# Splitting the GpSimd output stage of the expert phase over more weight steps: context merge, gating, scatter-add and buffer release

A Trainium2 kernel in raw Bass, reviewed for correctness before it was run.

## The reference

~~~python
import jax, jax.numpy as jnp
from jax import lax
import numpy as np
D_MODEL = 1024
BATCH = 1
SEQ = 256
DEPTH = 1
DEC_BATCH = 1
DEC_SEQ = 1024
PAST_LEN = 512
GRID_W = 64
D_MIX = D_MODEL
D_FOURIER = D_MIX // 2
N_FOURIER_GROUPS = 4
FOURIER_GROUP_W = D_FOURIER // N_FOURIER_GROUPS
D_RET = D_MIX - D_FOURIER
N_RET_HEADS = 4
HEAD_DIM = D_RET // N_RET_HEADS
CHUNK = 128
N_EXPERTS = 16
EC_CAPACITY_FACTOR = 2
D_EXPERT_FF = 2816
ROPE_BASE = 10000.0
EPS = 1e-6
D_IN_PROJ = D_FOURIER + 5 * D_RET
LOG_GAMMA_FWD = np.log(1.0 - 2.0 ** (-5.0 - np.arange(N_RET_HEADS))).astype(np.float32)
LOG_GAMMA_BWD = np.log(1.0 - 2.0 ** (-5.5 - np.arange(N_RET_HEADS))).astype(np.float32)
kernel_name = "hybrid_fnet_retention_ec_moe_diffusion_step"
def rmsnorm(x, g):
    xf = x.astype(jnp.float32)
    r = lax.rsqrt(jnp.mean(xf * xf, axis=-1, keepdims=True) + EPS)
    return (xf * r).astype(x.dtype) * g
def fourier_mix(u, w_fmix):
    b, n, _ = u.shape
    ug = u.reshape(b, n, N_FOURIER_GROUPS, FOURIER_GROUP_W).astype(jnp.float32)
    f = jnp.fft.fft2(ug, axes=(1, 3), norm="ortho").real.astype(u.dtype)
    y = jnp.einsum('bngw,gwv->bngv', f, w_fmix)
    return y.reshape(b, n, D_FOURIER)
def _rotate(t, ang):
    p = ang.shape[-1]
    cos = jnp.cos(ang)[None, :, None, :]
    sin = jnp.sin(ang)[None, :, None, :]
    t1, t2 = t[..., :p], t[..., p:]
    return jnp.concatenate([t1 * cos - t2 * sin, t1 * sin + t2 * cos], axis=-1)
def axial_rope(t):
    n = t.shape[1]
    rows_n = n // GRID_W
    row = jnp.repeat(jnp.arange(rows_n, dtype=jnp.float32), GRID_W)
    col = jnp.tile(jnp.arange(GRID_W, dtype=jnp.float32), rows_n)
    half = HEAD_DIM // 2
    n_pairs = half // 2
    freqs = ROPE_BASE ** (-jnp.arange(n_pairs, dtype=jnp.float32) / n_pairs)
    tr = _rotate(t[..., :half], row[:, None] * freqs[None, :])
    tc = _rotate(t[..., half:], col[:, None] * freqs[None, :])
    return jnp.concatenate([tr, tc], axis=-1)
def chunk_retention(q, k, v, log_gamma, s0):
    b, h, n, dh = q.shape
    nc = n // CHUNK
    lg = jnp.asarray(log_gamma)
    i = jnp.arange(CHUNK, dtype=jnp.float32)
    diff = i[:, None] - i[None, :]
    dmat = jnp.where(diff[None] >= 0, jnp.exp(lg[:, None, None] * jnp.maximum(diff, 0.0)[None]), 0.0)
    q_dec = jnp.exp(lg[:, None] * (i[None, :] + 1.0))
    k_dec = jnp.exp(lg[:, None] * (CHUNK - 1.0 - i[None, :]))
    s_dec = jnp.exp(lg * CHUNK)
    def split(t):
        return t.reshape(b, h, nc, CHUNK, dh).transpose(2, 0, 1, 3, 4)
    def step(s, qkv):
        qc, kc, vc = qkv
        att = jnp.einsum('bhid,bhjd->bhij', qc, kc) * dmat
        o = (jnp.einsum('bhij,bhje->bhie', att, vc)
             + jnp.einsum('bhid,bhde->bhie', qc * q_dec[:, :, None], s))
        s = s * s_dec[:, None, None] + jnp.einsum('bhjd,bhje->bhde', kc * k_dec[:, :, None], vc)
        return s, o
    s_end, o = lax.scan(step, s0, (split(q), split(k), split(v)))
    o = o.transpose(1, 2, 0, 3, 4).reshape(b, h, n, dh)
    return o, s_end
def head_groupnorm(o):
    mu = jnp.mean(o, axis=-1, keepdims=True)
    var = jnp.mean(jnp.square(o - mu), axis=-1, keepdims=True)
    return (o - mu) * lax.rsqrt(var + EPS)
def retention_mixer(p, s_fwd0, s_bwd0, use_rope):
    b, n, _ = p.shape
    q, k, v, gf, gb = jnp.split(p.astype(jnp.float32), 5, axis=-1)
    q = q.reshape(b, n, N_RET_HEADS, HEAD_DIM)
    k = k.reshape(b, n, N_RET_HEADS, HEAD_DIM)
    v = v.reshape(b, n, N_RET_HEADS, HEAD_DIM)
    if use_rope:
        q = axial_rope(q)
        k = axial_rope(k)
    k = k * (HEAD_DIM ** -0.5)
    q, k, v = (t.transpose(0, 2, 1, 3) for t in (q, k, v))
    of, sf = chunk_retention(q, k, v, LOG_GAMMA_FWD, s_fwd0)
    ob, sb = chunk_retention(jnp.flip(q, 2), jnp.flip(k, 2), jnp.flip(v, 2), LOG_GAMMA_BWD, s_bwd0)
    ob = jnp.flip(ob, 2)
    of = head_groupnorm(of).transpose(0, 2, 1, 3).reshape(b, n, D_RET)
    ob = head_groupnorm(ob).transpose(0, 2, 1, 3).reshape(b, n, D_RET)
    y = jax.nn.silu(gf) * of + jax.nn.silu(gb) * ob
    return y.astype(p.dtype), sf, sb
def ec_moe(h, w_router, w_gate, w_up, w_down):
    b, n, d = h.shape
    t = b * n
    ht = h.reshape(t, d)
    aff = jax.nn.softmax(ht.astype(jnp.float32) @ w_router.astype(jnp.float32), axis=-1)
    cap = EC_CAPACITY_FACTOR * t // N_EXPERTS
    gates, idx = lax.top_k(aff.T, cap)
    xs = ht[idx]
    a = jnp.einsum('ecd,edf->ecf', xs, w_gate)
    u = jnp.einsum('ecd,edf->ecf', xs, w_up)
    y = jnp.einsum('ecf,efd->ecd', jax.nn.silu(a) * u, w_down) * gates[..., None].astype(h.dtype)
    out = jnp.zeros((t, d), h.dtype).at[idx.reshape(-1)].add(y.reshape(-1, d))
    return out.reshape(b, n, d)
def trunk_layer(x, mod, s_fwd0, s_bwd0, use_rope, norm1_g, norm2_g, w_in, w_fmix, w_out,
                w_router, w_gate, w_up, w_down):
    shift1, scale1, gate1, shift2, scale2, gate2 = jnp.split(mod, 6, axis=-1)
    h = rmsnorm(x, norm1_g) * (1.0 + scale1) + shift1
    p = h @ w_in
    yf = fourier_mix(p[..., :D_FOURIER], w_fmix)
    yr, sf, sb = retention_mixer(p[..., D_FOURIER:], s_fwd0, s_bwd0, use_rope)
    x = x + gate1 * (jnp.concatenate([yf, yr], axis=-1) @ w_out)
    h2 = rmsnorm(x, norm2_g) * (1.0 + scale2) + shift2
    x = x + gate2 * ec_moe(h2, w_router, w_gate, w_up, w_down)
    return x, sf, sb
def setup_inputs(seed: int = 0) -> dict:
    key = jax.random.key(seed)
    ks = jax.random.split(key, 20)
    f32 = jnp.float32
    nrm = lambda k, shape, s: jax.random.normal(k, shape, f32) * s
    return {
        "x_prompt": nrm(ks[0], (BATCH, SEQ, D_MODEL), 1.0),
        "x_sample": nrm(ks[1], (DEC_BATCH, DEC_SEQ, D_MODEL), 1.0),
        "state_ret": nrm(ks[2], (DEC_BATCH, DEPTH, 2, N_RET_HEADS, HEAD_DIM, HEAD_DIM), 0.5),
        "c": nrm(ks[3], (DEC_BATCH, D_MODEL), 1.0),
        "c_ctx": nrm(ks[4], (D_MODEL,), 1.0),
        "norm1_g": 1.0 + nrm(ks[5], (DEPTH, D_MODEL), 0.01),
        "norm2_g": 1.0 + nrm(ks[6], (DEPTH, D_MODEL), 0.01),
        "final_g": 1.0 + nrm(ks[7], (D_MODEL,), 0.01),
        "w_mod": nrm(ks[8], (DEPTH, D_MODEL, 6 * D_MODEL), D_MODEL ** -0.5),
        "b_mod": nrm(ks[9], (DEPTH, 6 * D_MODEL), 0.01),
        "w_in": nrm(ks[10], (DEPTH, D_MODEL, D_IN_PROJ), D_MODEL ** -0.5),
        "w_fmix": nrm(ks[11], (DEPTH, N_FOURIER_GROUPS, FOURIER_GROUP_W, FOURIER_GROUP_W), FOURIER_GROUP_W ** -0.5),
        "w_out": nrm(ks[12], (DEPTH, D_MIX, D_MODEL), D_MIX ** -0.5),
        "w_router": nrm(ks[13], (DEPTH, D_MODEL, N_EXPERTS), D_MODEL ** -0.5),
        "w_gate": nrm(ks[14], (DEPTH, N_EXPERTS, D_MODEL, D_EXPERT_FF), D_MODEL ** -0.5),
        "w_up": nrm(ks[15], (DEPTH, N_EXPERTS, D_MODEL, D_EXPERT_FF), D_MODEL ** -0.5),
        "w_down": nrm(ks[16], (DEPTH, N_EXPERTS, D_EXPERT_FF, D_MODEL), D_EXPERT_FF ** -0.5),
    }
def reference(x_prompt, x_sample, state_ret, c, c_ctx, norm1_g, norm2_g, final_g, w_mod, b_mod,
              w_in, w_fmix, w_out, w_router, w_gate, w_up, w_down):
    xp = x_prompt
    bp = x_prompt.shape[0]
    zeros_s = jnp.zeros((bp, N_RET_HEADS, HEAD_DIM, HEAD_DIM), jnp.float32)
    xs = x_sample
    ctx_states = []
    for l in range(DEPTH):
        mod_ctx = (jax.nn.silu(c_ctx) @ w_mod[l] + b_mod[l])[None, None, :]
        mod_lat = (jax.nn.silu(c) @ w_mod[l] + b_mod[l])[:, None, :]
        xp, sf, sb = trunk_layer(xp, mod_ctx, zeros_s, zeros_s, False, norm1_g[l], norm2_g[l],
                                 w_in[l], w_fmix[l], w_out[l], w_router[l], w_gate[l], w_up[l], w_down[l])
        ctx_states.append(jnp.stack([sf, sb], axis=1))
        s_f0 = state_ret[:, l, 0].astype(jnp.float32)
        s_b0 = state_ret[:, l, 1].astype(jnp.float32)
        xs, _, _ = trunk_layer(xs, mod_lat, s_f0, s_b0, True, norm1_g[l], norm2_g[l],
                               w_in[l], w_fmix[l], w_out[l], w_router[l], w_gate[l], w_up[l], w_down[l])
    y_prompt = rmsnorm(xp, final_g)
    y_sample = rmsnorm(xs, final_g)
    state_ret_new = jnp.stack(ctx_states, axis=1).astype(x_prompt.dtype)
    return (y_prompt, y_sample, state_ret_new)
_drawn_inputs = setup_inputs
def setup_inputs(seed=0):
    import zlib
    import numpy as np
    out = dict(_drawn_inputs(seed))
    spreads = {}
    factors = {'norm1_g': 4.282, 'norm2_g': 4.21, 'final_g': 5.737}
    for name, (base, spread) in spreads.items():
        noise = np.random.default_rng([zlib.crc32(name.encode()), seed]).standard_normal(out[name].shape)
        drawn = base * np.exp(spread * noise) if base else spread * noise
        out[name] = __import__('jax').numpy.asarray(drawn.astype(out[name].dtype))
    for name, factor in factors.items():
        out[name] = (out[name] * factor).astype(out[name].dtype)
    return out
~~~

## The kernel before

This version passed the check below.

Parts that the change does not touch are left out, as marked.

~~~python
import numpy as np
import concourse.bass as bass
from concourse import mybir
from contextlib import ExitStack
F32 = mybir.dt.float32
F32R = mybir.dt.float32r
I32 = mybir.dt.int32
U32 = mybir.dt.uint32
ALU = mybir.AluOpType
ACT = mybir.ActivationFunctionType
AX = mybir.AxisListType
P = 128
D = 1024
NK = D // P
N_S, N_P = 1024, 256
N = N_S + N_P
TS, TP = N_S // P, N_P // P
T = TS + TP
H = 4
DIN = 3072
E = 16
FF = 2816
CS, CP = 2 * N_S // E, 2 * N_P // E
C = CS + CP
W_STEP = 256
STEPS = FF // W_STEP
EPS = 1e-6
SCALE = P ** -0.5
# ... lines 29 to 64 left out
def build(nc, io, stop_after="G"):
    ctx = ExitStack()
    with ctx:
        def sem(name):
            sems.append(nc.alloc_semaphore(name=name))
            return sems[-1]
        sems = []
        def sb(name, shape, dt=F32, c=ctx):
            return c.enter_context(nc.sbuf_tensor(name, shape, dt))
        def ps(name, shape, c, dt=F32):
            return c.enter_context(nc.psum_tensor(name, shape, dt))
        catT = io["catT"] if "catT" in io else nc.dram_tensor("catT", [D, N], F32).ap()
        acc = io["acc"] if "acc" in io else nc.dram_tensor("acc", [N, D], F32).ap()
        xn2 = nc.dram_tensor("xn2", [N, D], F32).ap()
# ... lines 79 to 95 left out
        with ExitStack() as c:
            WR = 2
# ... lines 98 to 117 left out
            with nc.Block() as block:
# ... lines 119 to 136 left out
                def _(pe):
# ... lines 138 to 141 left out
                    for k in range(NK):
                        pe.wait_ge(a_w[k % WR], 16 * (k // WR + 1))
                        for j in range(6 * NK):
                            mm = pe.matmul(mps[:, j, :], wm[:, k % WR, j * P:(j + 1) * P], cond[:, k, :],
                                           start=(k == 0 and j == 0), stop=(k == NK - 1), skip_group_check=True)
                        mm.then_inc(a_wused, 1)
                    for n, (k, g) in enumerate(groups):
# ... lines 149 to 170 left out
                def _(gp):
                    gp.memset(nhalf[:], -0.5).then_inc(a_half, 1)
                    gp.wait_ge(a_sq, T)
                    gp.tensor_scalar(ssum[:], ssum[:], 1.0 / D, EPS, ALU.mult, ALU.add).then_inc(a_mean, 1)
                    gp.wait_ge(a_mean, 1)
                    gp.wait_ge(a_half, 1)
# ... lines 177 to 183 left out
                def _(dve):
# ... lines 185 to 187 left out
                    for t in range(T):
                        dve.tensor_scalar(x[:, t, :], x[:, t, :], rstd[:, t:t + 1], None, ALU.mult).then_inc(a_xn, 1)
                    dve.wait_ge(a_wused, NK)
                    dve.wait_ge(a_vtc, 1)
# ... lines 192 to 194 left out
                    for m in range(2):
                        gm = vecT[:, 48 + 8 * m:56 + 8 * m].unsqueeze(2).broadcast_to([P, NK, 2])
                        dve.scalar_tensor_tensor(scaleA[:, m, :, :], modT[:, 1 + 3 * m, :, :], 1.0, gm,
                                                 ALU.add, ALU.mult).then_inc(a_scale, 1)
                    dve.wait_ge(a_scale, 2)
                    for n, (k, g) in enumerate(groups):
# ... lines 201 to 205 left out
                        dve.tensor_scalar(hfull[:, n % 2, 0:b - a], tps[n % 3][:, 0:b - a],
                                          scaleA[:, 0, k, r:r + 1], modT[:, 0, k, r:r + 1],
                                          ALU.mult, ALU.add).then_inc(a_full, 1)
        with ExitStack() as c:
            NG = 4
# ... lines 211 to 214 left out
            AT = sb("AT", [P, T, 2, P], F32, c)
            qTd = sb("qTd", [P, T, 2, P], F32, c)
            S = sb("S", [P, T, 2, P], F32, c)
# ... lines 218 to 254 left out
            w_in = io["w_in"][0].rearrange("(k p) (s c) -> k p s c", p=P, s=6)
            nc.clear_and_free_semaphores([sm for sm in sems if sm.name.startswith("a_") and sm not in (a_const, *a_x)])
            state_in, state_out = io["state_ret"], io["state_out"]
            ORDER = [9, 8] + list(range(TS - 1, -1, -1))
# ... lines 259 to 262 left out
            with nc.Block() as block:
                @block.sync
                def _(sp):
# ... lines 266 to 270 left out
                    sp.sem_inc(b_finout, 32)
                    def row_tile(h, k, gates, use):
                        lo, hi = (4, 6) if gates else (1, 4)
                        sp.wait_ge(b_hi, use + 1)
                        sp.wait_ge(b_lo, use + 1)
# ... lines 276 to 284 left out
                    def body(h, last):
                        for k in range(NK):
                            row_tile(h, k, True, NK + 2 * NK * h + k)
                        for g in range(T + 4):
                            if g < NK and not last:
                                row_tile(h + 1, g, False, 2 * NK * (h + 1) + g)
                            if g == 4:
# ... lines 292 to 295 left out
                            if g >= 4:
# ... lines 297 to 300 left out
                                sp.dma_start(dst, yT[:, j % 2, :]).then_inc(b_yout[j % 2], 16)
                        if not last:
                            sp.wait_ge(b_o, T * (h + 1))
                            first_states(h + 1)
# ... lines 305 to 309 left out
                def _(pe):
# ... lines 311 to 313 left out
                    def project(t, use, w, cols):
                        for k in range(NK):
                            for a, b in ((0, 0), (0, 1), (1, 0)):
                                mm = pe.matmul(proj[use % 2][:, 0:cols], hT[a][:, k, t * P:(t + 1) * P], w[b][:, k, :],
                                               start=(k == 0 and a == b), stop=(k == NK - 1 and a == 1))
                        mm.then_inc(b_proj, 1)
                    def body(h, last):
# ... lines 321 to 349 left out
                        for g in range(T + 3):
                            if g < T:
# ... lines 352 to 367 left out
                                for d in range(2):
                                    alone = (t, d) in ((TS, 0), (T - 1, 1))
                                    mm = pe.matmul(ops[g % 2][:, d * P:(d + 1) * P], AT[:, t, d, :],
                                                   p[:, t, 2 * P:3 * P], start=True, stop=alone)
                                    if not alone:
                                        mm = pe.matmul(ops[g % 2][:, d * P:(d + 1) * P], qTd[:, t, d, :],
                                                       S[:, t, d, :], start=False, stop=True)
# ... lines 375 to 382 left out
                def _(act):
                    for sm, n in ((b_hi, NG), (b_gate, 2), (b_trc, 1), (b_yc, 1)):
                        act.sem_inc(sm, n)
                    def split_hi(h, k, gates):
                        act.wait_ge(b_raw[k % NG], 16 * (4 * h + (2 if gates else 0) + k // NG + 1))
                        dst, cols = (wg[0], 256) if gates else (wq[0], 384)
                        act.activation(dst[:, k, :], raw[:, k % NG, 0:cols], ACT.Copy).then_inc(b_hi, 1)
                    for k in range(NK):
                        split_hi(0, k, False)
                    act.wait_ge(b_tab, 5 * 16)
                    def body(h, last):
# ... lines 394 to 411 left out
                        for g in range(T + 3):
                            if g < T:
                                act.wait_ge(b_proj, 2 * T * h + T + g + 1)
                                act.wait_ge(b_zg, T * h + g + 1)
                                act.activation(p[:, ORDER[g], 0:2 * P], proj[g % 2][:, 0:2 * P],
                                               ACT.Silu).then_inc(b_gate, 1)
                            if g < NK and not last:
                                split_hi(h + 1, g, False)
                            if g >= 3:
# ... lines 421 to 426 left out
                def _(dve):
                    for sm, n in ((b_lo, NG), (b_ud, 1), (b_atm, 1), (b_z, 2)):
                        dve.sem_inc(sm, n)
                    def split_lo(h, k, gates):
                        dve.wait_ge(b_hi, NG + 2 * NK * h + (NK if gates else 0) + k + 1)
                        (w_hi, w_lo), cols = (wg, 256) if gates else (wq, 384)
                        dve.tensor_tensor(w_lo[:, k, :], raw[:, k % NG, 0:cols], w_hi[:, k, :].bitcast(F32),
                                          ALU.subtract).then_inc(b_lo, 1)
# ... lines 435 to 437 left out
                    def body(h, last):
                        sd = [sdec[:, bass.ds(h, 1), d] for d in range(2)]
                        for s in range(T + 2):
                            if s < TS:
# ... lines 442 to 444 left out
                                for a in range(2):
                                    tab = rope[:, s, a, :].unsqueeze(1).broadcast_to([P, 2, P])
                                    op = dve.tensor_tensor(rt[:, a, :, :], qk, tab, ALU.mult)
                                op.then_inc(b_rt, 1)
                            if s < NK:
                                split_lo(h, s, True)
                            if 1 <= s <= T:
# ... lines 452 to 457 left out
                                if t < TS - 1:
                                    op = dve.scalar_tensor_tensor(S[:, t + 1, 0, :], S[:, t, 0, :], sd[0], uf,
                                                                  ALU.mult, ALU.add)
                                if 1 <= t < TS:
                                    op = dve.tensor_copy(S[:, t - 1, 1, :], ub)
# ... lines 463 to 466 left out
                                if t == TS + 1:
                                    dve.scalar_tensor_tensor(fin[:, 0, :], S[:, t, 0, :], sd[0], uf, ALU.mult, ALU.add)
                                    dve.scalar_tensor_tensor(fin[:, 1, :], ub, sd[1], fin[:, 1, :],
                                                             ALU.mult, ALU.add).then_inc(b_fin, 1)
                                    op = dve.tensor_copy(S[:, t - 1, 1, :], ub)
                                op.then_inc(b_ud, 1)
                            if s >= 2:
# ... lines 474 to 476 left out
                                dve.tensor_tensor(AT[:, t, :, :], att[:, 0:P].unsqueeze(1).broadcast_to([P, 2, P]), m,
                                                  ALU.mult).then_inc(b_atm, 1)
                        dve.wait_ge(b_ud, 1 + T * h + T)
                        for n in range(TS - 1):
# ... lines 481 to 483 left out
                            dve.scalar_tensor_tensor(S[:, t - 1, 1, :], S[:, t, 1, :], sd[1], S[:, t - 1, 1, :],
                                                     ALU.mult, ALU.add).then_inc(b_sb, 1)
                        for j in range(T + 1):
                            if j < T:
# ... lines 488 to 494 left out
                                op.then_inc(b_mv, 1)
                            if j < NK and not last:
                                split_lo(h + 1, j, False)
                            if j >= 1:
# ... lines 499 to 501 left out
                                for d in range(2):
                                    op = dve.tensor_scalar(z[:, i % 2, d, :], ops[i % 2][:, d * P:(d + 1) * P],
                                                           mv[:, i % 2, d, 0:1], rs[:, i % 2, d:d + 1],
                                                           ALU.subtract, ALU.mult)
                                op.then_inc(b_z, 1)
                    heads(dve, body)
                @block.gpsimd
                def _(gp):
# ... lines 510 to 512 left out
                    def body(h, last):
                        for s in range(T + 1):
# ... lines 515 to 522 left out
                            if s >= 1:
# ... lines 524 to 526 left out
                                gp.tensor_tensor(qTd[:, t, :, :], qkT[:, t % 2, 0, :].unsqueeze(1).broadcast_to([P, 2, P]),
                                                 qd, ALU.mult).then_inc(b_qtd, 1)
                        for j in range(T + 1):
                            if j < T:
# ... lines 531 to 534 left out
                            if j >= 1:
# ... lines 536 to 538 left out
                                zi = z[:, i % 2, :, :].rearrange("p d c -> p (d c)")
                                gp.tensor_tensor(zi, zi, p[:, ORDER[i], 0:2 * P], ALU.mult).then_inc(b_zg, 1)
                                gp.wait_ge(b_zg, T + T * h + i + 1)
                                gp.wait_ge(b_yt, T * h + i + 1)
# ... lines 543 to 545 left out
        with ExitStack() as c:
            NG = 4
# ... lines 548 to 551 left out
            M = sb("M", [P, H, 2, P], F32, c)
# ... lines 553 to 556 left out
            UT = sb("UT", [P, N], F32, c)
            Ue = sb("Ue", [P, 513], F32, c)
            Uo = sb("Uo", [P, 512], F32, c)
            Z = sb("Z", [P, 6, 2, P], F32, c)
# ... lines 561 to 574 left out
            with nc.Block() as block:
# ... lines 576 to 600 left out
                def _(pe):
                    def project(g):
                        pe.wait_ge(c_hi, NG + NK * g + NK)
                        pe.wait_ge(c_lo, NG + NK * g + NK)
                        for q, (a, b) in enumerate(token_groups):
                            pe.wait_ge(c_ut, 3 * g + q + 1)
                            for k in range(NK):
                                for i, j in ((0, 0), (0, 1), (1, 0)):
                                    mm = pe.matmul(up[q][:, 0:b - a], w[i][:, k, :], hT[j][:, k, a:b],
                                                   start=(k == 0 and i == j), stop=(k == NK - 1 and i == 1))
                            mm.then_inc(c_up, 1)
                    def mix(g):
# ... lines 613 to 660 left out
                def _(act):
                    for sm, n in ((c_hi, NG), (c_ut, 3), (c_za, 1), (c_ya, 1)):
                        act.sem_inc(sm, n)
                    def split_hi(g):
                        for k in range(NK):
                            act.wait_ge(c_raw[k % NG], 16 * (2 * g + k // NG + 1))
                            if k == 0 and not isinstance(g, int):
                                act.wait_ge(c_up, 3 * g)
                            act.activation(w[0][:, k, :], raw[:, k % NG, :], ACT.Copy).then_inc(c_hi, 1)
# ... lines 670 to 737 left out
        L = sb("L", [P, T, E])
        gates = [sb("gate1", [P, 2, D]), sb("gate2", [P, 2, D])]
        with ExitStack() as c:
            NW = 2
# ... lines 742 to 780 left out
            with nc.Block() as block:
                @block.sync
                def _(sp):
# ... lines 784 to 792 left out
                    def step(n, slot):
                        if inside(n, 0):
                            if not isinstance(n, int) or n >= 2:
                                sp.wait_ge(d_x1, n - 1)
                            if isinstance(n, int) and n >= TS:
                                src = io["x_prompt"][0, (n - TS) * P:(n - TS + 1) * P, :]
                            else:
                                src = io["x_sample"][0, bass.ds(n * P, P), :]
                            sp.dma_start(xt[:, slot, :], src).then_inc(d_x[slot], 16)
                        if inside(n, 2) and (not isinstance(n, int)):
                            sp.wait_ge(d_clo, 2 + n + 1)
                            sp.dma_start(rawc[:, slot, :, :], catv[:, :, bass.ds((n + 2) * P, P)]).then_inc(d_cat[slot], 16)
# ... lines 805 to 815 left out
                def _(pe):
# ... lines 817 to 829 left out
                    def step(n, slot):
                        if inside(n, 0):
                            pe.wait_ge(d_clo, 2 + n + 1)
                            pe.wait_ge(d_gx, n + 1)
                            for half in range(2):
                                for k in range(NK):
                                    for a, b in ((0, 0), (0, 1), (1, 0)):
                                        mm = pe.matmul(ops[slot][:, half * 512:(half + 1) * 512], ca[a][:, slot, k, :],
                                                       wo[b][:, k, half * 512:(half + 1) * 512],
                                                       start=(k == 0 and a == b), stop=(k == NK - 1 and a == 1))
                            mm.then_inc(d_mm, 1)
                        if inside(n, -2):
# ... lines 842 to 854 left out
                def _(act):
                    for sm, n in ((d_chi, 2), (d_h2, 1), (d_lc, 1)):
                        act.sem_inc(sm, n)
                    for k in range(NK):
                        act.wait_ge(d_raw[k % NW], 16 * (k // NW + 1))
                        act.activation(wo[0][:, k, :], rawo[:, k % NW, :], ACT.Copy).then_inc(d_hi, 1)
                        if k % 2:
                            act.wait_ge(d_bc, NK * (k // 2 + 1))
                            act.activation(gates[k // 4][:, k // 2 % 2, :], ops[k // 2 % 2][:], ACT.Copy).then_inc(d_bcc, 1)
                    def split(m, slot):
                        act.wait_ge(d_cat[slot], 8 * (m - slot) + 16)
# ... lines 866 to 887 left out
                def _(dve):
# ... lines 889 to 891 left out
                    for k in range(NK):
                        for n in range(4 * k, 4 * k + 4):
# ... lines 894 to 896 left out
                            dve.tensor_scalar(diag[:, n % 2, :], ident[:], modT[:, which, n % NK, r:r + 1], None,
                                              ALU.mult).then_inc(d_diag, 1)
                        dve.wait_ge(d_hi, k + 1)
                        dve.tensor_tensor(wo[1][:, k, :], rawo[:, k % NW, :], wo[0][:, k, :].bitcast(F32),
# ... lines 901 to 907 left out
                    def step(n, slot):
                        if inside(n, 1):
                            split(n + 1, 1 - slot)
                        if inside(n, -1):
                            t, r, at = n - 1, group(n, -1), 1 - slot
                            dve.wait_ge(d_mm, 2 + t + 1)
                            dve.wait_ge(d_st[at], 16 * (t - at) + 32)
                            dve.tensor_tensor(x1[:, at, :], ops[at][:], gates[0][:, r, :],
                                              ALU.mult).then_inc(d_gx, 1)
                            dve.wait_ge(d_rs, t + 1)
                            dve.tensor_scalar(xn[:, at, :], x1[:, at, :], rs[:, at, :], None, ALU.mult).then_inc(d_xn, 1)
                    schedule(dve, step)
                @block.gpsimd
                def _(gp):
                    def step(n, slot):
                        if inside(n, -1):
# ... lines 924 to 927 left out
                            waits(gp, (d_sq, t + 1))
                            gp.tensor_scalar(ss[:, at, :], ss[:, at, :], 1.0 / D, EPS, ALU.mult, ALU.add).then_inc(d_ms, 1)
                            gp.wait_ge(d_ms, t + 1)
                            gp.tensor_tensor(rs[:, at, :], ss[:, at, :], nhalf[:, 0:1], ALU.pow).then_inc(d_rs, 1)
# ... lines 932 to 934 left out
        with ExitStack() as c:
# ... lines 936 to 946 left out
            ROUNDS = CS // 8
            with nc.Block() as block:
# ... lines 949 to 962 left out
                def _(dve):
# ... lines 964 to 974 left out
                    rcp = sm_[:].unsqueeze(2).broadcast_to([P, T, E])
                    dve.tensor_tensor(affP[:, :, 0:E], L[:, 0:TS, :], rcp[:, 0:TS, :], ALU.mult)
                    dve.tensor_tensor(affP[:, 0:TP, 32:48], L[:, TS:T, :], rcp[:, TS:T, :], ALU.mult).then_inc(e_aff, 1)
                    dve.wait_ge(e_tb, 1)
                    own(dve.tensor_copy(top[:], tb[:]))
# ... lines 980 to 985 left out
                    own(dve.tensor_copy(idxf[:], idxu[:]))
                    dve.tensor_copy(vals[32:48, CP:2 * CP], vals[32:48, 0:CP]).then_inc(e_f, 1)
                    dve.tensor_scalar(idxf[32:48, :], idxf[32:48, :], float(N_S), None, ALU.add).then_inc(e_f, 1)
                    dve.wait_ge(e_tt, 1)
# ... lines 990 to 1001 left out
        with ExitStack() as c:
            RING = 3
            G_, U_, D_ = 0, 1, 2
# ... lines 1005 to 1007 left out
            X = sb("X", [P, NK, 2 * C], F32R, c)
# ... lines 1009 to 1011 left out
            ul, ua, hf = sb("ul", [P, 2, C], F32, c), sb("ua", [P, 2, C], F32, c), sb("hf", [P, 2, C], F32, c)
            yp = sb("yp", [CP, D], F32, c)
            xg = [sb("xgS", [CS, D], F32, c), sb("xgP", [CP, D], F32, c)]
            ys = [sb("ysS", [CS, D], F32, c), sb("ysP", [CP, D], F32, c)]
            gi, si = sb("gi", [P, 2], I32, c), sb("si", [P, 2], I32, c)
            gc = sb("gc", [P, 2], F32, c)
            psG, psU = ps("psG", [P, 2, 512], c), ps("psU", [P, 2, 512], c)
            psS = ps("psS", [CS, 2, 512], c)
            psP = ps("psP", [2 * CP, 2, 512], c)
            XT = slice(2 * C, 3 * C)
            f_raw = [[sem(f"f_raw{n}{j}") for j in range(RING)] for n in "GUD"]
# ... lines 1023 to 1027 left out
            f_gi, f_si, f_got, f_xt, f_xm = sem("f_gi"), sem("f_si"), sem("f_got"), sem("f_xt"), sem("f_xm")
            f_xh, f_x, f_y, f_ys, f_sc = sem("f_xh"), sem("f_x"), sem("f_y"), sem("f_ys"), sem("f_sc")
            f_sum, f_free = sem("f_sum"), sem("f_free")
            USES = [len(range(j, STEPS, RING)) for j in range(RING)]
            LAST = [max(range(j, STEPS, RING)) for j in range(RING)]
# ... lines 1033 to 1056 left out
            with nc.Block() as block:
                @block.sync
                def _(sp):
                    def body(e, first, last):
                        for i in range(STEPS):
                            s = STEPS * e + i
                            for kind in (G_, U_, D_):
                                if not first or i >= RING:
                                    back = RING if i >= RING else STEPS + i - LAST[i]
                                    sp.wait_ge(f_lo[kind], 2 * (s - back + 1))
# ... lines 1067 to 1077 left out
                def _(pe):
# ... lines 1079 to 1091 left out
                    def down(e, i):
# ... lines 1093 to 1096 left out
                        for f in range(2):
                            pe.wait_ge(f_lo[D_], 2 * s + f + 1)
                            h = hid[:, i % 2, f, :]
                            latent_hi, latent_lo, context_hi, context = (h[:, 0:CS], h[:, C + CP:2 * C],
                                                                         h[:, CS:C], h[:, CS:C + CP])
                            for w, out, x in ((0, psS, latent_hi), (0, psS, latent_lo), (0, psP, context),
                                              (1, psS, latent_hi), (1, psP[0:CP], context_hi)):
                                for half in range(2):
                                    mm = pe.matmul(out[:, half, :], x, wD[w][:, i % 2, f, half * 512:(half + 1) * 512],
                                                   start=(i == 0 and f == 0 and w == 0 and x is not latent_lo),
                                                   stop=(i == STEPS - 1 and f == 1 and w == 1), skip_group_check=True)
                        mm.then_inc(f_d, 1)
                    def transpose_rows(k, bank):
                        out = psU[:, bank, XT]
                        pe.transpose(out[:, 0:CS], xg[0][:, k * P:(k + 1) * P], ident[:])
                        return pe.transpose(out[:, CS:C], xg[1][:, k * P:(k + 1) * P], ident[0:CP, 0:CP])
                    pe.wait_ge(f_got, 32)
                    for k in range(NK):
                        if k >= 2:
                            pe.wait_ge(f_xm, k - 1)
                        transpose_rows(k, k % 2).then_inc(f_xt, 1)
                    def body(e, first, last):
                        for i in range(STEPS):
                            s = STEPS * e + i
# ... lines 1121 to 1124 left out
                            pe.wait_ge(f_ua, s + 1)
                            if i > STEPS - NK and not last:
                                pe.wait_ge(f_xm, NK * (e + 1) + i - (STEPS - NK))
                            if i == 0:
                                pe.wait_ge(f_xm, NK * (e + 1))
                            mm = gate_or_up(U_, psU, e, i)
                            if i >= STEPS - NK and not last:
                                if i == STEPS - NK:
                                    pe.wait_ge(f_got, 32 * (e + 2))
# ... lines 1134 to 1140 left out
                def _(act):
# ... lines 1142 to 1152 left out
                    def take_y(e):
                        act.wait_ge(f_d, 2 + STEPS * e)
                        act.wait_ge(f_si, e)
                        for dst, src, scale in ((ys[0], psS[:], gc[:, 0:1]), (ys[1], psP[0:CP], 1.0),
                                                (yp, psP[CP:2 * CP], 1.0)):
                            op = act.activation(dst[:].rearrange("p (a d) -> p a d", a=2), src, ACT.Copy, scale=scale)
                        op.then_inc(f_y, 1)
                    hi(G_, 0, 0)
                    hi(U_, 0, 0)
                    x_hi(0)
                    def body(e, first, last):
                        for i in range(STEPS):
                            s, n = STEPS * e + i, following(e, i)
                            end = last and i == STEPS - 1
                            act.wait_ge(f_g, s + 1)
                            act.activation(gl[:], psG[:, :, C:2 * C], ACT.Copy).then_inc(f_gl, 1)
                            if not end:
                                hi(G_, *n)
                            act.wait_ge(f_ga, 1 + s + 1)
                            act.activation(sg[:], ga[:], ACT.Silu).then_inc(f_sg, 1)
                            act.wait_ge(f_u, s + 1)
                            act.activation(ul[:], psU[:, :, C:2 * C], ACT.Copy).then_inc(f_ul, 1)
                            if not end:
                                hi(U_, *n, halves=(0,) if i == STEPS - 1 else (0, 1))
                            act.wait_ge(f_hf, s + 1)
                            act.activation(hid[:, i % 2, :, 0:C], hf[:], ACT.Copy).then_inc(f_hh, 1)
                            if i == STEPS - 1 and not last:
                                x_hi(e + 1)
                                hi(U_, *n, halves=(1,))
                            if i == 0 and not first:
                                take_y(e)
                    experts(act, body)
                    take_y(E)
                @block.vector
                def _(dve):
# ... lines 1188 to 1190 left out
                    def x_mod(k, bank):
                        src = psU[:, bank, XT]
                        for r, a, b in ((0, 0, CS), (1, CS, C)):
                            op = dve.tensor_scalar(xm[:, k, a:b], src[:, a:b], scaleA[:, 1, k, r:r + 1],
                                                   modT[:, 3, k, r:r + 1], ALU.mult, ALU.add)
                        return op
                    def x_lo(e):
# ... lines 1198 to 1218 left out
                    x_lo(0)
                    def body(e, first, last):
                        for i in range(STEPS):
                            s, n = STEPS * e + i, following(e, i)
                            end = last and i == STEPS - 1
                            if i == 0 and not last:
                                dve.tensor_copy(gi[:].unsqueeze(2), pair(idxT, e + 1)).then_inc(f_gi, 1)
                            dve.wait_ge(f_gl, s + 1)
                            dve.tensor_tensor(ga[:], psG[:, :, 0:C], gl[:], ALU.add).then_inc(f_ga, 1)
                            if i == 0 and not first:
                                for_scatter(e)
                            final = i == STEPS - 1
                            if final:
                                down_hi(e, i, s)
                            for half in range(1 if final else 2):
                                if not end:
                                    lo_half(dve, G_, *n, half)
                            if not final:
                                down_hi(e, i, s)
                            dve.wait_ge(f_ul, s + 1)
                            dve.tensor_tensor(ua[:], psU[:, :, 0:C], ul[:], ALU.add).then_inc(f_ua, 1)
                            dve.wait_ge(f_ua, 1 + s + 1)
                            dve.wait_ge(f_sg, s + 1)
                            dve.wait_ge(f_hl, s + 1)
                            dve.tensor_tensor(hf[:], sg[:], ua[:], ALU.mult).then_inc(f_hf, 1)
                            if not end:
                                if final:
                                    lo_half(dve, G_, *n, 1)
                                else:
                                    for half in range(2 if i == 0 else 1):
                                        lo_half(dve, U_, *n, half)
                            dve.wait_ge(f_hh, s + 1)
                            for dst, a, b in ((C, CS, C), (C + CP, 0, CS)):
                                op = dve.tensor_tensor(hid[:, i % 2, :, dst:dst + b - a], hf[:, :, a:b],
                                                       hid[:, i % 2, :, a:b].bitcast(F32), ALU.subtract)
                            op.then_inc(f_hl, 1)
                            if i >= STEPS - NK and not last:
                                x_mod(i - (STEPS - NK), 0).then_inc(f_xm, 1)
                            if final and not last:
                                x_lo(e + 1)
                            if not end and i:
                                for half in range(0 if final else 1, 2):
                                    lo_half(dve, U_, *n, half)
                    experts(dve, body)
                    for_scatter(E)
                @block.gpsimd
                def _(gp):
                    gp.sem_inc(f_free, 1)
                    def gather(e):
                        waits(gp, (f_gi, e + 1))
                        for r, n in ((0, CS), (1, CP)):
                            gp.indirect_dma_start(xg[r][:], None, xn2[:], bass.IndirectOffsetOnAxis(ap=gi[0:n, r:r + 1], axis=0)
                                                  ).then_inc(f_got, 16)
                    def scatter(e):
                        gp.wait_ge(f_y, 1 + e)
                        gp.tensor_tensor(ys[1][:], ys[1][:], yp[:], ALU.add).then_inc(f_sum, 1)
                        waits(gp, (f_sum, 2 * e - 1))
                        gp.tensor_scalar(ys[1][:], ys[1][:], gc[0:CP, 1:2], None, ALU.mult).then_inc(f_sum, 1)
                        gp.wait_ge(f_sum, 2 * e)
                        gp.tensor_tensor(ys[0][:], ys[0][:], gates[1][:, 0, :], ALU.mult)
                        gp.tensor_tensor(ys[1][:], ys[1][:], gates[1][0:CP, 1, :], ALU.mult).then_inc(f_ys, 1)
                        waits(gp, (f_ys, e))
                        for r, n in ((0, CS), (1, CP)):
                            gp.indirect_dma_start(acc[:], bass.IndirectOffsetOnAxis(ap=si[0:n, r:r + 1], axis=0), ys[r][:], None,
                                                  compute_op=ALU.add).then_inc(f_sc, 16)
                    gather(0)
                    def body(e, first, last):
                        for i in range(STEPS):
                            if i == 0 and not last:
                                gp.wait_ge(f_xt, NK)
                                if not first:
                                    gp.wait_ge(f_u, STEPS * e)
                                gather(e + 1)
                            for half in range(2):
                                lo_half(gp, D_, e, i, half)
                            if i == 0 and not first:
                                scatter(e)
                            if i == 2 and not first:
                                gp.wait_ge(f_sc, 32 * e)
                                gp.sem_inc(f_free, 1)
                    experts(gp, body)
                    scatter(E)
                    gp.wait_ge(f_sc, 32 * E)
        with ExitStack() as c:
            xf = sb("xf", [P, T, D], F32, c)
            gf = sb("gf", [P, D], F32, c)
            sq = sb("sqG", [P, 2, D], F32, c)
            ss, rs = sb("ssG", [P, T], F32, c), sb("rsG", [P, T], F32, c)
            g_g, g_x = sem("g_g"), a_x
            g_sq, g_ms, g_rs, g_y, g_out = sem("g_sq"), sem("g_ms"), sem("g_rs"), sem("g_y"), sem("g_out")
            with nc.Block() as block:
                @block.sync
                def _(sp):
                    for t in range(T):
                        sp.dma_start(xf[:, t, :], acc[t * P:(t + 1) * P, :]).then_inc(g_x[t], 16)
                        if t == 0:
                            sp.dma_start(gf[:], io["final_g"].rearrange("(a d) -> a d", a=1).broadcast_to([P, D])
                                         ).then_inc(g_g, 16)
                    for t in range(T):
                        sp.wait_ge(g_y, t + 1)
                        dst = (io["y_sample"][0, t * P:(t + 1) * P, :] if t < TS else
                               io["y_prompt"][0, (t - TS) * P:(t - TS + 1) * P, :])
                        sp.dma_start(dst, xf[:, t, :]).then_inc(g_out, 16)
                    sp.wait_ge(g_out, 16 * T)
                @block.scalar
                def _(act):
                    for t in range(T):
                        act.wait_ge(g_x[t], 32)
                        if t >= 2:
                            act.wait_ge(g_sq, t - 1)
                        act.activation(sq[:, t % 2, :], xf[:, t, :], ACT.Square, accum_out=ss[:, t:t + 1]).then_inc(g_sq, 1)
                @block.gpsimd
                def _(gp):
                    for t in range(T):
                        gp.wait_ge(g_sq, t + 1)
                        gp.tensor_scalar(ss[:, t:t + 1], ss[:, t:t + 1], 1.0 / D, EPS, ALU.mult, ALU.add).then_inc(g_ms, 1)
                        gp.wait_ge(g_ms, t + 1)
                        gp.tensor_tensor(rs[:, t:t + 1], ss[:, t:t + 1], nhalf[:, 0:1], ALU.pow).then_inc(g_rs, 1)
                @block.vector
                def _(dve):
                    dve.wait_ge(g_g, 16)
                    for t in range(T):
                        dve.wait_ge(g_rs, t + 1)
                        dve.scalar_tensor_tensor(xf[:, t, :], xf[:, t, :], rs[:, t:t + 1], gf[:], ALU.mult,
                                                 ALU.mult).then_inc(g_y, 1)
_OUT = [("y_prompt", (1, N_P, D)), ("y_sample", (1, N_S, D)), ("state_out", (1, 1, 2, H, P, P))]
def kernel(x_prompt, x_sample, state_ret, c, c_ctx, norm1_g, norm2_g, final_g, w_mod, b_mod,
# ... lines 1346 to 1353 left out
    io = {k[3:]: nc.dram_tensor(k, v.shape, mybir.dt.from_np(v.dtype), kind="ExternalInput").ap() for k, v in arrays.items()}
    for k, shape in _OUT:
        io[k] = nc.dram_tensor(k, shape, F32, kind="ExternalOutput").ap()
# ... lines 1357 to 1361 left out
~~~

## The change

For every expert after the first, GpSimd finishes the previous expert's output rows while it also subtracts the low halves of the down weights. The change spreads that finishing work. The context rows are merged and gated at step 0. The multiplication by `gates[1]` and the two accumulating DMAs follow at step 1, and the buffers are released at step 3. The down weights of step 1 then wait behind less work, and the scatter keeps two steps to land before GpSimd waits on it.

~~~diff
--- before.py
+++ after.py
@@ -1268,16 +1268,17 @@
                         waits(gp, (f_gi, e + 1))
                         for r, n in ((0, CS), (1, CP)):
                             gp.indirect_dma_start(xg[r][:], None, xn2[:], bass.IndirectOffsetOnAxis(ap=gi[0:n, r:r + 1], axis=0)
                                                   ).then_inc(f_got, 16)
-                    def scatter(e):
+                    def finish_context(e):
                         gp.wait_ge(f_y, 1 + e)
                         gp.tensor_tensor(ys[1][:], ys[1][:], yp[:], ALU.add).then_inc(f_sum, 1)
                         waits(gp, (f_sum, 2 * e - 1))
                         gp.tensor_scalar(ys[1][:], ys[1][:], gc[0:CP, 1:2], None, ALU.mult).then_inc(f_sum, 1)
+                    def scatter(e):
                         gp.wait_ge(f_sum, 2 * e)
-                        gp.tensor_tensor(ys[0][:], ys[0][:], gates[1][:, 0, :], ALU.mult)
-                        gp.tensor_tensor(ys[1][:], ys[1][:], gates[1][0:CP, 1, :], ALU.mult).then_inc(f_ys, 1)
+                        gp.tensor_tensor(ys[1][:], ys[1][:], gates[1][0:CP, 1, :], ALU.mult)
+                        gp.tensor_tensor(ys[0][:], ys[0][:], gates[1][:, 0, :], ALU.mult).then_inc(f_ys, 1)
                         waits(gp, (f_ys, e))
                         for r, n in ((0, CS), (1, CP)):
                             gp.indirect_dma_start(acc[:], bass.IndirectOffsetOnAxis(ap=si[0:n, r:r + 1], axis=0), ys[r][:], None,
                                                   compute_op=ALU.add).then_inc(f_sc, 16)
@@ -1291,13 +1292,16 @@
                                 gather(e + 1)
                             for half in range(2):
                                 lo_half(gp, D_, e, i, half)
                             if i == 0 and not first:
+                                finish_context(e)
+                            if i == 1 and not first:
                                 scatter(e)
-                            if i == 2 and not first:
+                            if i == 3 and not first:
                                 gp.wait_ge(f_sc, 32 * e)
                                 gp.sem_inc(f_free, 1)
                     experts(gp, body)
+                    finish_context(E)
                     scatter(E)
                     gp.wait_ge(f_sc, 32 * E)
         with ExitStack() as c:
             xf = sb("xf", [P, T, D], F32, c)
~~~

## The check

The check is the build for the chip, then a run in the instruction-level simulator with its race detector on. The run must end, and the outputs must be finite and agree with the reference within bounds. The ways it can end:

A. it passes
B. a data race: two accesses to the same memory (SBUF, PSUM or DRAM) that nothing orders, a PSUM bank conflict among them
C. a semaphore race: a wait that different increments can meet, or an increment or clear that is not ordered with a wait and can change what the wait sees
D. deadlock or hang: instructions wait on each other for ever, whether the build finds the cycle, the simulator stops, or the run times out
E. NaN or inf turns up in an output or on the way
F. wrong values: finite, but they differ from the reference by more than the check allows
G. a read of memory that was never written or still holds another tile's data, or an access out of bounds
H. the build refuses the kernel: no space, an operand or instruction that the hardware rules do not allow, or a check of the builder such as low-precision accumulation
I. the chip stops the program with an error

## The review, before the run

The numbers are `STEPS = 11`, `E = 16`, `CS = 128` and `CP = 32`. Only the GpSimd stream changes. `finish_context(e)` and `scatter(e)` handle the output that ACT took in `take_y(e)`, for e = 1..16. Trips 1..15 run inside `body`, and e = 16 runs after the loop.

**f_sum.** `finish_context` increments it twice per e. Its middle wait is `2 * e - 1`, and `scatter` waits for `2 * e`. At e = 1 the values are 1 and 2; at e = 16 they are 31 and 32. Only GpSimd increments it, in program order. The `lo_half(gp, D_, e, 1, half)` calls that now fall in between touch the down weights, not `ys`. The read of `ys[1]` after the `gc` multiply is still behind its wait. Safe.

**f_ys.** The two multiplies are swapped, and the increment moved with the last one, now on `ys[0]`. `waits(gp, (f_ys, e))` sees one increment per e. The uncounted `ys[1]` multiply precedes the counted one on the same engine, which is the shape the old code had with the roles reversed. The counted instruction now covers all 128 partitions instead of 32, so the order is no weaker. Neither multiply reads the other's output. Safe.

**ys, yp, gc and si inputs.** ACT writes `ys[0]`, `ys[1]` and `yp`, then increments `f_y` on the last write. `gp.wait_ge(f_y, 1 + e)` opens `finish_context`, which always precedes `scatter` in the same stream, so `ys[0]` is covered too. `take_y` waits on `f_si`, so `gc` and `si` are ordered transitively.

**Reuse of those buffers.** This place deserves the least trust, because `ys`, `yp`, `gc` and `si` are now held longer. Their next writers are `for_scatter(e + 1)` on DVE and `take_y(e + 1)` on ACT, both at step 0 of the next expert, or after the loop when e + 1 is `E`. The body of `for_scatter` is not shown, but `f_free` is evidently its gate, and `take_y` follows through `f_si`. `f_free` starts at 1 and gains one per trip 1..15, reaching 16, enough for `for_scatter(E)`. The increment still follows `gp.wait_ge(f_sc, 32 * e)`, which now comes at step 3 after a scatter at step 1. Had the release come before the scatter, that wait would block for ever; it does not.

**Scatter against scatter.** The DMA page of the Trainium skill says accumulates to the same bytes need the earlier one's semaphore. Each scatter adds 2 × 16 to `f_sc`, and trip e waits for 32e at step 3, before `scatter(e + 1)`. For e = 16, trip 15 has waited for 480; the final wait is 512. Within one scatter, the sample and prompt rows of `acc` are disjoint, as before. The gather reads `xn2`, a different tensor.

**Deadlock.** GpSimd blocks at step 0 on `f_y`, exactly as before. That needs DVE's `for_scatter(e)`, whose `f_free` increment came at step 3 of trip e − 1, earlier in GpSimd's stream. Reaching that step needs nothing from DVE's next trip. `lo_half` at step 1 previously ran after the whole scatter and now runs after only part of it, so it gains no new dependency. The counts that `scatter` itself names, `f_sum` and `f_ys`, are GpSimd's own increments. `f_sc` depends only on DMAs already issued.

**End of loop.** `finish_context(E)` precedes `scatter(E)`, and the closing `gp.wait_ge(f_sc, 32 * E)` stands before the final phase reads `acc`.

**Trip 0.** All three conditions have `not first`, so nothing runs without a producer.

**Shapes and numerics.** Operands, slices and the order of operations on each element are identical. There are no new tiles, PSUM accesses or dtypes. GpSimd's multiplies and adds still touch only SBUF.

What remains is the hidden text of `for_scatter`, `lo_half` and `experts`. A wait there that counted on the old step numbers would be the only way to break this. Every visible semaphore keeps its totals and relative order.

A 94%, B 2%, C 1%, D 1%, E 0.3%, F 0.7%, G 0.3%, H 0.5%, I 0.2%.

Forecast: A

## The result

The version passed the check.

## Which parts matter

Each of these was run through the same check:

- the change without its part at lines 1295 to 1296 (from `scatter(e)`) of the kernel before: deadlocked ("DeadlockException: Deadlock detected! / simulate(): machine quiescent with 46 timeline(s) still parked — deadlock: /   core 0 I-10014: parked on SemWait { wait: SyncWait { sync_type: semaphore, id: 220, ant_name: Some("f_g"), wait_mode: sem_ge_reg, wait_value: None, wait_reg: Some("Activation_tmp_10002") }, receive_overhead_ns: 8 }")

## Why

**The merge must come before the gate multiply.** `scatter(e)` opens with `gp.wait_ge(f_sum, 2 * e)`, and the only increments of `f_sum` in the printed code stand in `finish_context`, two per call. In trip e, GpSimd calls `finish_context(e)` at `i == 0` and `scatter(e)` at `i == 1`, so the count reaches 2e for that wait: 2 in trip 1 and 30 in trip 15. After the loop, `finish_context(E)` brings it to 32 for `scatter(E)`.

The run with a part left out shows what this rests on. Without the change at lines 1295 to 1296, the body calls `scatter(e)` at step 0 and never calls `finish_context`.
- In trip 1, GpSimd then waits for `f_sum` to reach 2 while it stands at 0.
- The only remaining increments are in `finish_context(E)`, after `experts(gp, body)` in the same stream. The waiter comes first and the holder later on one in-order engine, so the wait can never be met.
- GpSimd also makes `lo_half(gp, D_, e, i, half)`, and the step-1 halves lie behind the stuck wait. PE's `pe.wait_ge(f_lo[D_], 2 * s + f + 1)` for expert 1, step 1 has s = 12, if `down` forms s as `body` does, and needs 25. Twelve steps of two halves give 24, if each half counts one.
- The tool line shows ACT parked on `f_g`. That fits a PE that no longer issues gate products, so ACT is a victim and not the origin. The message does not print the GpSimd wait; that link is read from the code.

**The release must follow the scatter.** At `i == 3`, `gp.wait_ge(f_sc, 32 * e)` asks for the 32 increments of the scatter issued at `i == 1` of the same trip, on top of those of earlier trips. Left at `i == 2` it would still follow the scatter and should hold, with less slack. At a step before the scatter it would hang: trip 1 would wait for 32 at 0. Both are not run.

**The end of the loop.** Without `finish_context(E)`, `scatter(E)` would wait for 32 with only 30 counted and hang (not run).

**The buffers are held longer.** ACT overwrites `ys` and `yp` in `take_y(e + 1)`, behind `act.wait_ge(f_si, e)` read at its own argument. GpSimd releases them with `gp.sem_inc(f_free, 1)` only after both DMAs have landed. Step 3 of trip e comes before step 0 of trip e + 1 in GpSimd's stream, so the later release adds no cycle there. If the release came without the `f_sc` wait, `take_y` could overwrite rows still in flight, a data race (not run).

**The swapped multiplies.** They write different tiles, `ys[1]` and `ys[0]`. One increment of `f_ys` per call, on the later of the two, meets `waits(gp, (f_ys, e))`. Moving the multiplies without moving `.then_inc(f_ys, 1)` would leave the last one uncounted before the DMAs (not run).

**Not settled.** The pass covers the whole change. No run isolates the swap or the step-3 release, and none shows whether the kernel became faster. The body of `for_scatter`, where `f_free` must be awaited, is among the lines left out. That link rests on the visible counts and on the pass with the race detector on.

## On a chip

The GPSIMD Engine Reference of the Trainium skill says that consecutive Pool instructions do not hold the Q7 cores back from each other, and that an instruction completes only when all eight cores are done. The counted multiply of `ys[0]` comes second and spans all 128 partitions, so by that page and the code its completion should also cover the uncounted multiply of `ys[1]`. No chip run is shown, so this and any gain in time remain open.

## The review in hindsight

The forecast was right. The deciding step was the count of `f_sum`: "`finish_context` increments it twice per e", paired with the wait for `2 * e` and with the remark that `finish_context` "always precedes `scatter` in the same stream". That is the dependency which the run with the part left out breaks. The check of the loop's end, that `finish_context(E)` precedes `scatter(E)`, closed the other place where the same wait could hang.

The paragraph on the release also placed `gp.wait_ge(f_sc, 32 * e)` after the scatter in GpSimd's order and counted `f_free` up to 16.

One weakness is of emphasis. The review gave least trust to the reuse of `ys` and `yp`, and treated `f_sum` as closed arithmetic. It did not say that splitting the function makes every call site carry the producer, nor that a missed call would stop the down weights too, since GpSimd makes their low halves. The review did say that the gate on `f_free` lay in text not printed, and kept a little probability for it.

## What to carry to other kernels

When one function is split into a producing half and a waiting half, check each call site, the one after the loop included. A wait whose semaphore is incremented only by its own in-order stream hangs if too few of those increments stand ahead of it, as in the run with the part left out. Recount the semaphore per trip: increments before the wait, in code order, against the value awaited. In a deadlock report, do not assume that the printed waiter is the origin; follow the chain back to the engine whose own stream cannot go on.
